# A change to a kernel

A Trainium2 kernel in raw Bass. Each change is traced through the code before it is run; then its result is given, and at the end why.

## The inputs

From the reference program:

~~~python
D_MODEL = 1024
BATCH = 1
SEQ = 128
DEPTH = 4
DEC_BATCH = 1
DEC_SEQ = 512
PAST_LEN = 128
GRID_W = 64
N_MIXERS = 3
N_ATTN_LAYERS = (DEPTH + 2) // 3
N_RWKV_LAYERS = (DEPTH + 1) // 3
N_POOL_LAYERS = DEPTH // 3
MLA_HEADS = 16
Q_LORA_RANK = 384
KV_LORA_RANK = 256
QK_NOPE_DIM = 64
QK_ROPE_DIM = 32
V_HEAD_DIM = 64
ROPE_THETA = 10000.0
Q_BLOCK = 128
RWKV_HEAD = 64
RWKV_HEADS = D_MODEL // RWKV_HEAD
DECAY_LORA = 64
AAA_LORA = 64
GATE_LORA = 128
RWKV_GN_EPS = 64e-5
POOL_WINDOWS = (2, 4, 8, 16)
POOL_GROUP = D_MODEL // len(POOL_WINDOWS)
D_FF = -(-8 * D_MODEL // (3 * 256)) * 256
ALPHA = (2 * DEPTH) ** 0.25
BETA = (8 * DEPTH) ** -0.25
LN_EPS = 1e-5
RMS_EPS = 1e-6
kernel_name = 'hybrid_mla_rwkv7_pool_diffusion_step'
~~~

The reference program's inputs, by name, type and shape:

~~~text
x_prompt: float32 [1, 128, 1024]
x_sample: float32 [1, 512, 1024]
cache_ckv: float32 [1, 2, 128, 256]
cache_kpe: float32 [1, 2, 128, 32]
state_wkv: float32 [1, 1, 2, 16, 64, 64]
c: float32 [1, 1024]
c_ctx: float32 [1024]
ada_w: float32 [4, 1024, 6144]
ada_b: float32 [4, 6144]
ln_g: float32 [4, 2, 1024]
ln_b: float32 [4, 2, 1024]
ffn_wg: float32 [4, 1024, 2816]
ffn_wu: float32 [4, 1024, 2816]
ffn_wd: float32 [4, 2816, 1024]
mla_wq_a: float32 [2, 1024, 384]
mla_q_norm: float32 [2, 384]
mla_wq_b: float32 [2, 384, 1536]
mla_wkv_a: float32 [2, 1024, 288]
mla_kv_norm: float32 [2, 256]
mla_wkv_b: float32 [2, 256, 2048]
mla_wo: float32 [2, 1024, 1024]
rwkv_mu: float32 [1, 6, 1024]
rwkv_wr: float32 [1, 1024, 1024]
rwkv_wk: float32 [1, 1024, 1024]
rwkv_wv: float32 [1, 1024, 1024]
rwkv_w0: float32 [1, 2, 1024]
rwkv_w1: float32 [1, 2, 1024, 64]
rwkv_w2: float32 [1, 2, 64, 1024]
rwkv_a0: float32 [1, 2, 1024]
rwkv_a1: float32 [1, 2, 1024, 64]
rwkv_a2: float32 [1, 2, 64, 1024]
rwkv_g1: float32 [1, 1024, 128]
rwkv_g2: float32 [1, 128, 1024]
rwkv_k_k: float32 [1, 1024]
rwkv_k_a: float32 [1, 1024]
rwkv_r_k: float32 [1, 16, 64]
rwkv_lnx_g: float32 [1, 1024]
rwkv_lnx_b: float32 [1, 1024]
rwkv_wo: float32 [1, 1024, 1024]
pool_w: float32 [1, 4, 256, 256]
pool_scale: float32 [1, 1024]
~~~

## The kernel

This version passes the check below. Parts that the changes do not touch are left out, as marked.

~~~python
from collections import namedtuple
from contextlib import ExitStack
import numpy as np
import concourse.bass as bass
from concourse import mybir
F32 = mybir.dt.float32
F32R = mybir.dt.float32r
U32 = mybir.dt.uint32
ALU = mybir.AluOpType
ACT = mybir.ActivationFunctionType
AX = mybir.AxisListType
P = 128
D = 1024
KD = D // P
TS, TP = 512, 128
T = TS + TP
HT = T // 2
DEPTH = 4
PAST = 128
GRID_W = 64
HEADS = 16
# ... lines 22 to 31 left out
NCH = TS // P + 1
KEYS = PAST + T
OUT_BUFFERS = 4
CH = 8
RAW, RS = 3, 4
MIXER = [i % 3 for i in range(DEPTH)]
ADA_SLOTS, ADA_SPLITS = 4, 3
ADA_UNITS = 24
# ... lines 40 to 48 stand in the diff
USED_BASE = [LATE_STEPS + _n for _n in UNIT_BASE]
RED_BASE = [ADA_LATE + _n // 2 for _n in UNIT_BASE]
_UP = {**{_f: (_f,) for _f in range(10)}, **{_f: (_f + 2,) for _f in range(12, 20)}}
# ... lines 52 to 60 left out
CK = 64
NC = T // CK
# ... lines 63 to 73 left out
C_MLA_IN, C_MLA_V, C_MLA_HEADS, C_OUT = 6, 2, HEADS // 2, KD
C_RWKV_LORA, C_RWKV_UP, C_RWKV_RKV = 3, 5, 24
C_POOL = 2
HEADS_AT = C_MLA_IN + C_MLA_V
HEADS_AHEAD = 2
BLOCKS = 10
C_FFN = (NF * 2 * KD + NF * KD) // CH
C_MIX = [C_MLA_IN + C_MLA_V + C_MLA_HEADS + C_OUT, C_RWKV_LORA + C_RWKV_UP + C_RWKV_RKV + C_OUT, C_POOL]
# ... lines 82 to 84 left out
NCHUNK = LAYER_BASE[-1]
# ... lines 86 to 93 left out
class Chain:
    def __init__(self, eng, sem):
        self.eng, self.sem, self.n, self.loop = eng, sem, 0, None
    def enter(self, i, per):
        self.loop, self.start = (i, per), self.n
    def leave(self, iters):
        i, per = self.loop
        assert self.n - self.start == per, (self.n - self.start, per)
        self.n, self.loop = self.start + per * iters, None
    def __call__(self, ins):
        self.n += 1
        ins.then_inc(self.sem, 1)
        self.eng.wait_ge(self.sem, self.n if self.loop is None else self.loop[0] * self.loop[1] + self.n)
# ... lines 107 to 119 left out
FILLS = (("z0", -2), ("z1", -2), ("A0", 2), ("A1", 2), ("A2", 2), ("bonus", 2), ("norm", 3), ("spread0", 3), ("spread1", 3),
         ("V", 1), ("W", 1), ("X", 1))
OPENING = {-1: (("A0", 2), ("A1", 2), ("A2", 2), ("V", 1), ("W", 1), ("X", 1)),
# ... lines 123 to 126 left out
MLA_IN = (3, 4, 5, 0, 1, 2)
# ... lines 128 to 133 left out
def rwkv_chunks():
# ... lines 135 to 161 left out
    for t0 in range(0, len(tiles), CH):
        runs = []
        for c, k in tiles[t0:t0 + CH]:
# ... lines 165 to 170 left out
class Weights:
# ... lines 172 to 176 left out
    def leave(self, iters):
        i, per = self.loop
        assert self.tile - self.start == per * CH
        self.tile, self.loop = self.start + per * iters * CH, None
    def next(self, n=1):
        c, k = divmod(self.tile, CH)
# ... lines 183 to 193 left out
def build(nc, a, o):
    ctx = ExitStack()
    with ctx:
        def sb(name, shape, dt=F32, st=None):
            return (st or ctx).enter_context(nc.sbuf_tensor(name, shape, dt))
        def sem(name):
            return ctx.enter_context(nc.semaphore(name))
# ... lines 201 to 203 left out
        raw = sb("w_raw", [P, RAW, CH * P])
# ... lines 205 to 209 left out
        sc_c = sb("silu_c", [P, KD, 2])
# ... lines 211 to 227 left out
        PIECES = ((0, 0, HT, 0), (1, 0, TS - HT, 0), (1, TS - HT, HT, 1))
        w_land = [sem(f"w_land{i}") for i in range(RAW)]
        w_split = sem("w_split")
        w_hi_done = sem("w_hi_done")
        w_used = sem("w_used")
        w_part = [sem(f"w_part{i}") for i in range(RAW)]
        chain_dve, chain_act, chain_pool = sem("chain_dve"), sem("chain_act"), sem("chain_pool")
        stage_end = sem("stage_end")
# ... lines 236 to 242 stand in the diff
            pass
        def scope(fill):
            m = M()
            with ExitStack() as st:
                fill(m, lambda n, s, dt=F32: sb(n, s, dt, st))
            return m
        def f_ada(m, g):
            m.rows = g("ada_rows", [4, 6 * D])
            m.hi, m.lo = ([g(f"ada_{n}{i}", [P, 4, 512], F32R) for i in range(ADA_SPLITS)] for n in ("hi", "lo"))
            m.ring = [g(f"ada_ring{i}", [P, 4, 512]) for i in range(ADA_SLOTS)]
        def f_late(m, g):
# ... lines 254 to 261 stand in the diff
                m.t32 = g(f"f_t32{L}", [P, 2, T])
                m.part, m.owed = m.t32[:, 0, 0:ADA_UNITS // 2 * 32], m.t32[:, 1, 0:OWED // 2 * 32]
                m.sil, m.a32 = g(f"f_sil{L}", [P, 2, T]), g(f"f_a32{L}", [P, 2, T])
                m.ahi, m.alo = g(f"f_ahi{L}", [P, FHALF[0], T], F32R), g(f"f_alo{L}", [P, FHALF[0], T], F32R)
                m.unit = [g(f"f_unit{L}{i}", [P, 4, 512]) for i in range(2)]
                m.acc = g(f"f_acc{L}", [P, 2, 512])
            return f
        def f_ln(t):
            def f(m, g):
                g(f"ln_gap{t}", [P, (KD if t % 2 else 2 * KD) * T])
                m.X, m.S = g(f"ln_X{t}", [P, 3, T]), g(f"ln_S{t}", [P, 5, T])
                m.diag = [m.X[:, n, :] for n in range(2)]
            return f
        def f_mla(L):
            def f(m, g):
# ... lines 277 to 280 left out
                m.khi, m.klo = g(f"m_khi{L}", [P, 2, KEYS], F32R), g(f"m_klo{L}", [P, 2, KEYS], F32R)
                m.K = g(f"m_K{L}", [P, 2, KEYS])
                m.V = g(f"m_V{L}", [P, 6, D])
                with ExitStack() as e:
                    h = lambda n, s, dt=F32: sb(n, s, dt, e)
                    m.q32 = h(f"m_q32{L}", [P, 3, T])
                    m.c32 = h(f"m_c32{L}", [P, 2, KEYS])
# ... lines 288 to 293 left out
                m.O = g(f"m_O{L}", [P, T])
                m.diag = g(f"m_diag{L}", [P, BLOCKS, P])
                m.neg = g(f"m_neg{L}", [P, 2])
# ... lines 297 to 303 stand in the diff
            m.hset = [(g(f"r_hhi{i}", [P, KD, T], F32R), g(f"r_hlo{i}", [P, KD, T], F32R)) for i in range(2)]
            m.t32 = g("r_t32", [P, 2, T])
            m.xx = g("r_xx", [P, KD, T])
            m.o32 = g("r_o32", [P, OUT_BUFFERS, T])
            m.act32 = g("r_act", [P, T])
        def f_rwb(m, g):
# ... lines 310 to 313 left out
            flat = lambda t: t.rearrange("p a t -> p (a t)").rearrange("p (c a t) -> p c a t", c=NC, a=2)
            m.AR, m.BT, m.KT = ([None] * 3 for _ in range(3))
            m.AR[0] = [flat(x[:, 2 * d:2 * d + 2, :]) for d in range(2)]
# ... lines 317 to 366 left out
            m.hp = g("p_hp", [P, 2, T + 64])
            m.b = g("p_b", [P, 2, T + 64])
            m.cnt = g("p_cnt", [P, 4, T])
# ... lines 370 to 376 stand in the diff
        m_rwa, m_rwc, m_pool = scope(f_rwa), scope(f_rwc), scope(f_pool)
        r_d = nc.dram_tensor("r_scratch", (KD, P, T), F32, kind="Internal").ap()
        k_d = nc.dram_tensor("k_scratch", (KD, P, T), F32, kind="Internal").ap()
        v_d = nc.dram_tensor("v_scratch", (NCH, P, D), F32, kind="Internal").ap()
# ... lines 381 to 386 left out
        def sems(tag, names):
            return namedtuple("Sems", names)(*[sem(f"{tag}_{n}") for n in names.split()])
# ... lines 389 to 395 left out
        q_ln = uses("ln", dict(ksum=1, d=2, sh=KD - 2, sq=KD, cp=2, red=4, acc=2, tr=4, rd=1, var=1, sd=1, diag=2, bc=2, cen=KD, nrm=KD), 2 * DEPTH)
        ln_fin = sem("ln_fin")
        q_ffn = uses("ffn", dict(xa=KD, mm=NF, sil=NF, act=NF, hi=NF, lo=NF, down=2 * KD, upd=2 * KD), DEPTH)
        q_out = uses("out", dict(mm=KD, upd=KD), DEPTH)
        q_mla = dict(zip(m_mla, uses("mla", dict(
            tab=112, in_mm=6, in_ev=5, kr=1, st=2, rot=1, sums=2, v_mm=12, v_ev=12, head_mm=24, q_ev=16, sc=80, nmax=80, pexp=80, tr=80,
            pta=80, ptd=72, av=40, oev=16, diag=80, ohi=16, olo=16, cd=3, rsd=2, hi2=2, kc=1, klo=1, rec=40), len(m_mla))))
        q_rwa = sems("rwa", "val hi lo mm ev hid hidlo st xs")
        s_rst = [sem(f"rwa_store{i}") for i in range(OUT_BUFFERS)]
        q_rwb = sems("rwb", "const ready ld ldr ldv ldg scan kys ex e0 ka kksq spr til prod filled emptied ast ald inv xst xld "
                            "sc msk tk bk r rev u uev ds S0 S1 first y yev tsum tmu cen tsq tvar rsd trc zt zst sst vb st zlo back")
        s_zld = sem("rwb_zload")
# ... lines 408 to 417 left out
        def _(sp):
# ... lines 419 to 424 left out
            def stream(first, last):
                n = first
                while n < last:
                    loops = (last - n) // RAW
                    if n >= RAW and n % RAW == 0 and loops > 1:
                        with sp.Fori(0, loops) as i:
                            for u in range(RAW):
                                chunk(u, n, a["w"][i * RAW + (n + u)], i * RAW + (n + u - RAW + 1))
                        n += loops * RAW
                    else:
                        chunk(n % RAW, n, a["w"][n], n - RAW + 1 if n >= RAW else None)
                        n += 1
            def pieces(first, order, n0=0, n1=None):
                for n, runs in enumerate(order[n0:n1], first + n0):
                    if n >= RAW:
                        sp.wait_ge(w_split, n - RAW + 1)
                    k = 0
                    for c, k0, count in runs:
                        sp.dma_start(raw[:, n % RAW, k * P:(k + count) * P], a["w"][first + c][:, k0 * P:(k0 + count) * P]
                                     ).then_inc(w_part[n % RAW] if k else w_land[n % RAW], 16)
                        k += count
            def heads(L):
# ... lines 447 to 463 left out
                def values(j):
# ... lines 465 to 470 left out
                    for h in range(2):
                        n0 = j * P + 64 * h
                        sp.dma_start(m.v[b][HALF[h], :, :], v_d.rearrange("c (f t) n -> t (c f) n", f=2)[:, :, n0:n0 + CK]).then_inc(q.ldv, 16)
                        sp.dma_start(m.S0[b][HALF[h], :, :], a["s0"][j][HALF[h], :, HALF[h]]).then_inc(q.ldv, 16)
# ... lines 475 to 498 left out
                def inverses_in(j):
# ... lines 500 to 502 left out
                    if j >= 1:
                        sp.wait_ge(q.emptied, FILL["X", j - 1])
# ... lines 505 to 514 left out
                pieces(first, order, len(order) - 2, len(order) - 1)
# ... lines 516 to 523 left out
                pieces(first, order, len(order) - 1)
                for i in spans():
# ... lines 526 to 550 left out
                    if i == -2:
                        receptances(1)
                        stream(first + len(order), first + len(order) + RAW)
# ... lines 554 to 556 left out
            src = a["ada_w"][0].rearrange("(k p) n -> p k n", p=P)
            for u in range(ADA_FIRST):
                slot = u % ADA_SLOTS
                if u >= ADA_SLOTS:
                    sp.wait_ge(ada_lo, u - ADA_SLOTS + 1)
                sp.dma_start(m_ada.ring[slot][:, :, :],
                             src[:, 4 * (u % 2):4 * (u % 2) + 4, (u // 2) * 512:(u // 2 + 1) * 512]
# ... lines 564 to 578 stand in the diff
                    pieces(LAYER_BASE[L], rwkv_chunks(), 0, -2)
# ... lines 580 to 593 stand in the diff
                    pieces(LAYER_BASE[L], [[(c, 0, CH)] for c in MLA_IN])
                    stream(LAYER_BASE[L] + C_MLA_IN, LAYER_BASE[L + 1])
                else:
                    stream(LAYER_BASE[L], LAYER_BASE[L + 1])
        @block.gpsimd
        def _(pool):
            def split(raw_slot, slot, land, used, n1):
# ... lines 601 to 604 left out
                pool.wait_ge(w_hi_done, n1)
                half = CH * P // 2
                nc.gpsimd.tensor_tensor(wlo[:, slot, 0:half], raw[:, raw_slot, 0:half], whi[:, slot, 0:half].bitcast(F32),
# ... lines 608 to 619 stand in the diff
                def keys(j):
                    if j:
                        pool.wait_ge(q.emptied, FILL["bonus", j - 1])
# ... lines 623 to 647 left out
                def product(j):
# ... lines 649 to 669 left out
                for i in spans():
                    if 0 <= i + 2 < PAIRS:
                        scaled(i + 2, 0)
                        scaled(i + 2, 1)
                        product(i + 2)
# ... lines 675 to 683 left out
                stream(heads_at, heads_at + 2)
                pool.wait_ge(q.y, 10 * PAIRS)
                pool.wait_ge(q.emptied, FILL["bonus", FINAL])
                v = m.v[FINAL % 3]
# ... lines 688 to 696 stand in the diff
                    pool.wait_ge(q.rec, q.at.rec + 5 * j + u // 2 + 1)
# ... lines 698 to 710 stand in the diff
            heads_at = LAYER_BASE[mixed] + C_RWKV_LORA + C_RWKV_UP + C_RWKV_RKV
            stream(0, HEADS_AT + HEADS_AHEAD)
            attention(0)
            stream(HEADS_AT + HEADS_AHEAD + HEADS // 2, LAYER_BASE[mixed])
            landed, order = [0] * RAW, rwkv_chunks()
            def rwkv_pieces(n0, n1):
                for n, runs in enumerate(order[n0:n1], LAYER_BASE[mixed] + n0):
# ... lines 718 to 727 left out
            stream(heads_at + 2, LAYER_BASE[pooled] + RS)
            pool.wait_ge(pooled_tiles.val, pooled_tiles.at.val + KD)
            stream(LAYER_BASE[pooled] + RS, LAYER_BASE[again] + HEADS_AT + HEADS_AHEAD)
            attention(again)
            stream(LAYER_BASE[again] + HEADS_AT + HEADS_AHEAD + HEADS // 2, NCHUNK)
        @block.tensor
        def _(pe):
# ... lines 735 to 752 left out
            def ada():
                m = m_ada
                def turned_rows(cb):
                    pe.wait_ge(ada_row, cb + 1)
                    for n in range(4 * cb, 4 * cb + 4):
                        mm(ps[:, 6, 2 * n:2 * n + 2], m.rows[0:4, n * P:(n + 1) * P], fold, start=True, stop=True)
                for cb in range(ADA_FIRST // 2):
                    if cb >= 2:
                        pe.wait_ge(ada_row, cb - 1)
                    for kh in range(2):
                        unit = 2 * cb + kh
                        pe.wait_ge(ada_lo, unit + 1)
                        hi, lo = m.hi[unit % ADA_SPLITS], m.lo[unit % ADA_SPLITS]
                        for n, r in enumerate((hi, lo)):
                            for k in range(4):
                                last = mm(ps[0:4, 4 + cb % 2, :], sc_hl[:, 4 * kh + k, :], r[:, k, :],
                                          start=kh == 0 and n == 0 and k == 0, stop=kh == 1 and n == 1 and k == 3)
                        last.then_inc(ada_mm, 1)
                    if cb >= 2:
                        turned_rows(cb - 2)
                turned_rows(ADA_FIRST // 2 - 2)
                turned_rows(ADA_FIRST // 2 - 1)
                end()
                end()
            def twins(KT, hi, lo, pairs, ready, highs):
                chunks = [W.next(CH) for _ in pairs]
# ... lines 779 to 799 left out
            def selected(sums, n, b=2):
                part = sums.rearrange("p (c d t r) -> p c t d r", c=n, d=2, r=4)
# ... lines 802 to 804 left out
            def unit_sums(L):
                pe.wait_ge(unit_red, RED_BASE[L] + UNITS_OF[L] // 2)
                selected(m_ffn[L].part, ADA_UNITS // 2).then_inc(unit_sum, 1)
# ... lines 808 to 818 left out
            def totals(t, upd, at):
                m, q = m_ln[t], q_ln[t]
                pe.wait_ge(q.sh, q.at.sh + KD - 2)
                pe.wait_ge(q.acc, q.at.acc + 1)
                turned(t, m.S[:, 0, :], 2)
                pe.wait_ge(q.acc, q.at.acc + 2)
# ... lines 825 to 843 left out
            def ffn(L):
                m, q = m_ffn[L], q_ffn[L]
                f0, dn = 0, 0
                for nf in FHALF:
# ... lines 848 to 862 left out
                    for c in range(KD):
                        if c == 1:
                            pe.wait_ge(q.act, q.at.act + f0)
                        if L == 0 and f0 < NF and c == 1:
                            pe.wait_ge(unit_red, ADA_LATE + OWED // 2)
                            selected(m.owed, OWED // 2, 6).then_inc(unit_sum, 1)
# ... lines 869 to 895 left out
            def mla(L):
                m, q = m_mla[L], q_mla[L]
                if L:
                    for last in twins(KD, lambda k: m.hhi[:, k, :], lambda k: m.hlo[:, k, :], (0, 1), splits(q_split[2 * L]), (q_split[2 * L].hi, q_split[2 * L].at.hi)):
                        last.then_inc(q.in_mm, 1)
                for p in range(2 if L else 0, 4):
                    panel(KD, lambda k: m.hhi[:, k, :], lambda k: m.hlo[:, k, :], p,
                          None if p else splits(q_split[2 * L])).then_inc(q.in_mm, 1)
# ... lines 904 to 914 left out
                for p in range(4, 6):
                    b = 2 * p - 7
                    pe.wait_ge(q.in_ev, q.at.in_ev + p - 2)
                    panel(KD, lambda k: m.hhi[:, k, :], lambda k: m.hlo[:, k, :], b).then_inc(q.in_mm, 1)
# ... lines 919 to 1034 left out
                if L == 0:
                    pe.wait_ge(unit_red, ADA_LATE)
                    selected(m.part[:, :], ADA_LATE, 4).then_inc(unit_sum, 1)
# ... lines 1038 to 1041 left out
            def rwkv(L):
# ... lines 1043 to 1104 left out
                def scores(j, s):
# ... lines 1106 to 1111 left out
                    for d in range(2):
                        c = at(d, s)
                        t0, o0 = c * CK, 3 * CK * d
# ... lines 1115 to 1121 left out
                def turn_keys(j, s):
                    g, b = 10 * j + s, j % 3
                    wait(q.bk, g)
                    for d in range(2):
                        t0 = at(d, s) * CK
# ... lines 1127 to 1167 left out
                def solve(j, s):
                    g = 10 * j + s
                    if s == 0:
                        pe.wait_ge(q.emptied, FILL["X", j])
# ... lines 1172 to 1223 left out
                def corner(j, name):
                    X, A = m.XF[j % 2], m.stage[j % 2]
# ... lines 1226 to 1395 left out
        def _(act):
# ... lines 1397 to 1399 left out
            def ada():
                m = m_ada
                for u in range(ADA_FIRST + 3):
                    if u < ADA_FIRST:
                        act.wait_ge(ada_land[u % ADA_SLOTS], 16 * (u // ADA_SLOTS + 1))
                        if u >= ADA_SPLITS:
                            act.wait_ge(ada_mm, u - ADA_SPLITS + 1)
                        nc.scalar.copy(m.hi[u % ADA_SPLITS][:, :, :], m.ring[u % ADA_SLOTS][:, :, :]).then_inc(ada_hi, 1)
                    if u >= 4 and u % 2 == 0:
                        cb = u // 2 - 2
                        act.wait_ge(ada_mm, 2 * cb + 2)
                        nc.scalar.copy(m.rows[0:4, cb * 512:(cb + 1) * 512], ps[0:4, 4 + cb % 2, :]).then_inc(ada_row, 1)
# ... lines 1412 to 1414 left out
            def load_unit(L, h):
                if h >= 2:
                    act.wait_ge(unit_used, USED_BASE[L] + h - 1)
# ... lines 1418 to 1436 left out
            def squares(t, upd, at):
                m, q = m_ln[t], q_ln[t]
                af(warm, eps[:, 3:4], ACT.Sqrt, bias=eps[:, 3:4])
                for c in range(KD):
# ... lines 1441 to 1444 left out
                    if c in (4, 5):
                        nc.scalar.copy(m.X[:, c - 3, :], x[:, c, :]).then_inc(q.cp, 1)
# ... lines 1447 to 1482 left out
            def mla(L):
                m, q = m_mla[L], q_mla[L]
                jj = L // 3
                if L:
                    split_h(2 * L, x, lambda kt, cd: (hmix[:, 0, kt, cd:cd + 1], hmix[:, 1, kt, cd:cd + 1]), m.t32, m.hhi,
                            q_ln[2 * L - 1])
                else:
                    split_h(2 * L, x, lambda kt, cd: (mods[0][:, KD + kt, cd:cd + 1], mods[0][:, kt, cd:cd + 1]), m.t32, m.hhi)
# ... lines 1491 to 1495 left out
                for kt in range(2):
                    act.wait_ge(q.in_mm, q.at.in_mm + kt + 1)
                    nc.scalar.copy(halves(m.c32[:, kt, PAST:KEYS]), pair(kt)).then_inc(q.in_ev, 1)
                    act.wait_ge(q.in_ev, q.at.in_ev + kt + 1)
                    last = af(m.sq[:, kt, :], m.c32[:, kt, PAST:KEYS], ACT.Square)
                last.then_inc(q.st, 1)
                act.wait_ge(q.in_mm, q.at.in_mm + 4)
# ... lines 1503 to 1510 left out
                act.wait_ge(q.cd, q.at.cd + 2)
                nc.scalar.copy(m.khi[:, :, :], m.c32[:, :, :]).then_inc(q.hi2, 1)
                act.dma_start(o["ckv"][jj], m.c32[:, :, PAST + TS:KEYS]).then_inc(outs_done, 16)
                act.dma_start(o["kpe"][jj], m.kraw[0:32, TS:T]).then_inc(outs_done, 16)
                af(m.sq[:, 0, :], m.q32[:, 0, :], ACT.Square)
                for kt in range(1, 3):
                    act.wait_ge(q.in_mm, q.at.in_mm + kt + 4)
# ... lines 1518 to 1530 left out
                act.wait_ge(q.cd, q.at.cd + 3)
# ... lines 1532 to 1536 left out
                def expanded(j):
                    act.wait_ge(q.head_mm, q.at.head_mm + 3 * j + 1)
                    nc.scalar.copy(m.K[64:128, 1, :].rearrange("p (h t) -> p h t", h=2), ps[64:128, 0:2, 0:KEYS // 2]).then_inc(q.pta, 1)
# ... lines 1540 to 1552 left out
                    nc.scalar.copy(dst, ps[:, 5 if u < 8 else 4, 0:P]).then_inc(q.pta, 1)
                def hi_part(j, n):
                    t0, t1 = ((0, TS), (TS, T))[n]
                    act.wait_ge(q.oev, q.at.oev + 2 * j + n + 1)
# ... lines 1557 to 1564 stand in the diff
                    if j:
                        hi_part(j - 1, 1)
                    exponential(j, 1)
# ... lines 1568 to 1573 left out
            def rwkv(L):
# ... lines 1575 to 1579 left out
                for kt in range(KD):
# ... lines 1581 to 1587 left out
                    for cd, (t0, t1) in enumerate(((0, TS), (TS, T))):
                        last = af(x[:, kt, t0:t1], x[:, kt, t0:t1], ACT.Identity,
                                  bias=hmix[:, 1, kt, cd:cd + 1], scale=hmix[:, 0, kt, cd:cd + 1])
# ... lines 1591 to 1926 left out
            nc.scalar.copy(sc_hi[:, :, :], sc_c[:, :, :]).then_inc(s_init, 1)
# ... lines 1928 to 1938 left out
        def _(dve):
            end = Ends(dve)
            ch = Chain(dve, chain_dve)
            tt, ts, stt, cp = nc.vector.tensor_tensor, nc.vector.tensor_scalar, nc.vector.scalar_tensor_tensor, nc.vector.tensor_copy
            def ada():
                m = m_ada
                for u in range(ADA_FIRST):
                    dve.wait_ge(ada_hi, u + 1)
                    tt(m.lo[u % ADA_SPLITS][:, :, :], m.ring[u % ADA_SLOTS][:, :, :], m.hi[u % ADA_SPLITS][:, :, :].bitcast(F32),
                       ALU.subtract).then_inc(ada_lo, 1)
# ... lines 1949 to 1975 left out
            def unit_step(L, h):
# ... lines 1977 to 1980 left out
                acc, unit = m.acc, m.unit[h % 2]
                for k in range(4):
                    for cd in range(2):
                        by = sc_c[:, 4 * kh + k, cd:cd + 1]
# ... lines 1985 to 1990 left out
                last.then_inc(unit_used, 1)
                dve.wait_ge(unit_used, USED_BASE[L] + h + 1)
                if kh:
                    flat = acc.rearrange("p d n -> p (d n)")
                    out = m.owed[:, 32 * c:32 * c + 32] if h < owed else m.part[:, 32 * c - 16 * owed:32 * c - 16 * owed + 32]
                    nc.vector.tensor_reduce(out, flat.rearrange("p (b x) -> p b x", x=32), AX.X, ALU.add, apply_transpose=True).then_inc(unit_red, 1)
                    dve.wait_ge(unit_red, RED_BASE[L] + c + 1)
# ... lines 1998 to 2018 left out
            def sums(t, c, upd, at):
# ... lines 2020 to 2026 left out
                elif c == 3:
                    dve.wait_ge(q.d, q.at.d + 2)
                    dve.wait_ge(upd, at + 4)
                    add(m.X[:, 0, :], x[:, 0:4, :]).then_inc(q.red, 1)
# ... lines 2031 to 2033 left out
                elif c == 5:
                    dve.wait_ge(q.red, q.at.red + 2)
                    dve.wait_ge(q.cp, q.at.cp + 2)
                    add(m.S[:, 0, :], m.X[:, :, :]).then_inc(q.red, 1)
                    dve.wait_ge(q.sq, q.at.sq + 6)
                    add(m.S[:, 1, :], m.S[:, 2:5, :]).then_inc(q.red, 1)
                elif c == 6:
                    dve.wait_ge(q.red, q.at.red + 4)
                    dve.wait_ge(upd, at + 7)
                    tt(m.S[:, 0, :], m.S[:, 0, :], x[:, 6, :], ALU.add).then_inc(q.acc, 1)
                    dve.wait_ge(q.sq, q.at.sq + 7)
                    tt(m.S[:, 1, :], m.S[:, 1, :], m.S[:, 2, :], ALU.add).then_inc(q.acc, 1)
            def scales(t):
# ... lines 2047 to 2064 left out
                stt(cols[:, 5, :], cols[:, 4, :], 1.0 / D, cols[:, 2, :], ALU.mult, ALU.add).then_inc(q.var, 1)
# ... lines 2066 to 2069 left out
            def normalise(t, step, ahead=2):
# ... lines 2071 to 2078 left out
                for k in range(KD):
# ... lines 2080 to 2083 left out
                    step(k)
            def norm_and_split(t, t32, hhi, hlo, affine=True):
# ... lines 2086 to 2097 left out
                for kt in range(KD):
                    last = ts(x[:, kt, :], x[:, kt, :], lna[:, t % 2, 0, kt:kt + 1], lna[:, t % 2, 1, kt:kt + 1], ALU.mult, ALU.add)
                ch(last)
            def ffn(L):
# ... lines 2102 to 2106 left out
                for nf in FHALF:
# ... lines 2108 to 2119 left out
                    if L == 0 and f0 < NF:
                        dve.wait_ge(unit_sum, 2)
                        ch(cp(mods[0][:, 40:48, :], ps[:, 6, HT:HT + 16].rearrange("p (t c) -> p t c", c=2)))
                        shifted(0, 40, 48)
                    for c in range(KD):
# ... lines 2125 to 2127 left out
                        if ahead and f0 == NF and c == 4:
                            dve.wait_ge(unit_sum, L + 3)
# ... lines 2130 to 2152 left out
            def mla(L):
                m, q = m_mla[L], q_mla[L]
                jj = L // 3
                qn = C("qn").rearrange("p (l k) -> p l k", l=2)[:, jj, :]
                kvn = C("kvn").rearrange("p (l k) -> p l k", l=2)[:, jj, :]
                if L:
# ... lines 2159 to 2167 stand in the diff
                    c = m.c32[:, kt, PAST:KEYS]
# ... lines 2169 to 2174 stand in the diff
                for kt in range(3):
                    c = m.q32[:, kt, :]
                    last = stt(c, c, qn[:, kt:kt + 1], m.rs[:, 0, :], ALU.mult, ALU.mult)
                last.then_inc(q.cd, 1)
# ... lines 2179 to 2181 left out
                def expanded(j):
                    dve.wait_ge(q.head_mm, q.at.head_mm + 3 * j + 1)
                    cp(m.K[0:64, 0, :].rearrange("p (h t) -> p h t", h=2), ps[0:64, 0:2, 0:KEYS // 2])
# ... lines 2185 to 2187 left out
                def output(j, n):
                    t0, t1 = ((0, TS), (TS, T))[n]
# ... lines 2190 to 2192 left out
                    ch(cp(m.O[:, t0:t1], ps[:, 7, 0:t1 - t0]))
                    tt(m.O[:, t0:t1], ps[:, 6, 0:t1 - t0], m.O[:, t0:t1], ALU.mult).then_inc(q.oev, 1)
                def maximum(j, u):
                    g, b = BLOCKS * j + u, 2 * (u % 2)
                    dve.wait_ge(q.sc, q.at.sc + g + 1)
                    s, over = (ps[:, b:b + 2, 0:HT], AX.XY) if u < 8 else (ps[:, b, 0:P], AX.X)
                    ch(nc.vector.tensor_reduce(m.mx[:, u % 2:u % 2 + 1], s, over, ALU.max))
                    ts(m.neg[:, u % 2:u % 2 + 1], m.mx[:, u % 2:u % 2 + 1], -SM_SCALE, None, ALU.mult).then_inc(q.nmax, 1)
                def turned(j, u):
                    g = 5 * j + u // 2
                    dve.wait_ge(q.tr, q.at.tr + BLOCKS * j + u + 1)
                    if g >= 2:
# ... lines 2205 to 2227 stand in the diff
                for j in range(HEADS // 2):
                    expanded(j)
                    queries(j, 0)
# ... lines 2231 to 2235 left out
                        output(j - 1, 1)
                    maximum(j, 1)
                    for u in range(8):
                        turned(j, u)
# ... lines 2240 to 2250 stand in the diff
                output(HEADS // 2 - 1, 1)
                if L == 0:
                    dve.wait_ge(unit_sum, 1)
                    ch(cp(mods[0][:, 16:40, :], ps[:, 4, HT:HT + 8 * ADA_LATE].rearrange("p (t c) -> p t c", c=2)))
                    modulation(0, 16, 40)
                out_proj(L, mods[L % 2][:, 2 * KD:3 * KD, :])
            def rwkv(L):
                m, q = m_rwa, q_rwa
                def neighbours(kt):
# ... lines 2260 to 2262 left out
                    cp(xx[:, TS - 1:TS + 1], h[:, TS - 2:TS + 2:3])
                    for t0, t1 in ((0, TS), (TS, T)):
                        last = tt(xx[:, t0 + 1:t1 - 1], h[:, t0:t1 - 2], h[:, t0 + 2:t1], ALU.add)
                    ch(last)
                    ch(stt(xx, xx, 0.5, h, ALU.mult, ALU.subtract))
                ORDER = (0, 1, 4, 5, 2, 3)
                def lo_part(n):
                    idx, kt = divmod(n, KD)
                    dve.wait_ge(q.hi, n + 1)
                    hi, lo = m.hset[HSET[idx]]
                    tt(lo[:, kt, :], m.t32[:, kt % 2, :], hi[:, kt, :].bitcast(F32), ALU.subtract).then_inc(q.lo, 1)
# ... lines 2274 to 2277 left out
                def body(idx, kt):
# ... lines 2279 to 2281 left out
                    if idx >= 2 and kt == 0:
                        lo_part(n - 1)
# ... lines 2284 to 2286 left out
                    stt(m.t32[:, kt % 2, :], m.xx[:, kt, :], mu_c[:, ORDER[idx], kt:kt + 1], x[:, kt, :],
                        ALU.mult, ALU.add).then_inc(q.val, 1)
                    if n >= 1 and not (idx >= 2 and kt == 0):
                        lo_part(n - 1)
# ... lines 2291 to 2300 left out
                lo_part(6 * KD - 1)
                m, q = m_rwb, q_rwb
                SS = (q.S0, q.S1)
                flat = lambda t: t.rearrange("p c t -> p (c t)")
                dve.wait_ge(q_rwa.mm, DOWNS)
                ts(m.cols[:, :], rwp[:, :, 5], -1.0, 1.0, ALU.mult, ALU.add).then_inc(q.ready, 1)
# ... lines 2307 to 2325 left out
                def scan(j):
# ... lines 2327 to 2329 left out
                    for d in range(2):
                        nc.vector.tensor_tensor_scan(flat(m.PS[:, d, :, :]), flat(m.keep[:, :, :]), flat(m.LW[:, d, :, :]), 0.0, ALU.mult, ALU.add).then_inc(q.scan, 1)
# ... lines 2332 to 2350 left out
                def mean(j):
                    dve.wait_ge(q.tsum, j + 1)
                    ch(nc.vector.tensor_reduce(m.mu[:, :], m.ys[:, :, :], AX.X, ALU.add))
                    ts(m.mu[:, :], m.mu[:, :], 1.0 / 64, None, ALU.mult).then_inc(q.tmu, 1)
                def variance(j):
                    dve.wait_ge(q.tsq, j + 1)
                    nc.vector.tensor_reduce(m.var[:, :], m.y2[:, :, :], AX.X, ALU.add).then_inc(q.tvar, 1)
# ... lines 2358 to 2369 left out
                def lo_part(kt):
                    dve.wait_ge(q.st, kt + 1)
                    tt(m_rwc.hlo[:, kt, :], m_rwc.z32[:, kt, :], m_rwc.hhi[:, kt, :].bitcast(F32), ALU.subtract).then_inc(q.zlo, 1)
                def final_norm(j):
# ... lines 2374 to 2383 left out
                    nc.vector.tensor_reduce(m.var[:, :], y2, AX.X, ALU.add).then_inc(q.tvar, 1)
# ... lines 2385 to 2516 left out
            def pooling(L):
# ... lines 2518 to 2520 left out
                def lo_part(kt):
                    dve.wait_ge(qq.hi, qq.at.hi + kt + 1)
                    tt(m.hlo[:, kt, :], m.t32[:, kt % 2, :], m.hhi[:, kt, :].bitcast(F32), ALU.subtract).then_inc(qq.lo, 1)
# ... lines 2524 to 2646 left out
    for L in range(DEPTH):
# ... lines 2648 to 2704 left out
def kernel(**inputs):
# ... lines 2706 to 2711 left out
    stream = np.empty((NCHUNK, P, CH, P), np.float32)
# ... lines 2713 to 2717 left out
    parts = dict(
# ... lines 2719 to 2726 left out
    s0 = w["state_wkv"][0, 0].reshape(2, KD, 2, 64, 64)
# ... lines 2728 to 2730 left out
    arrays = dict(
# ... lines 2732 to 2734 left out
        s0=s0b,
# ... lines 2736 to 2754 left out
~~~

## The check

Each version is built for the chip and then run in the instruction-level simulator with its race detector on. The run must end, and the outputs must be finite and agree with the reference within bounds. A version can fail by a data race, a semaphore race, a deadlock, NaN or inf, wrong values, a read of memory that it has not written, or a refusal by the build. The simulator fills memory that was never written with NaN and refuses most reads of bytes that still belong to an earlier tile. The race detector takes semaphore waits and drains, with what follows from them, as order. Queue order serves between TensorE's matmuls and transposes, except in the row-tile case below; on another engine it does not order a compute instruction's write after an earlier compute instruction's read, whatever the distance. It also counts as data races, when nothing orders them, two engines on one PSUM bank and 32-partition quadrant, reads included; two matmuls from different row tiles of one tiling mode into one bank and quadrant; and two Pool instructions in which different Q7 cores both read or both write the same 16 partitions, the cores being counted from each operand's start partition. A wait on an engine's compute instruction covers its earlier compute instructions. Most reads of SBUF or PSUM bytes last written under another tensor's name are refused, padding included.

## Change 1, to the kernel above

~~~diff
--- before.py
+++ after.py
@@ -40,9 +40,12 @@
 UNIT = 4 * 512
 ADA_FIRST = 8
 ADA_LATE = 6
-LATE_STEPS = KD * ADA_LATE
-LATE_BUFFERS = 3
+EARLY = 2
+LATE_STEPS = KD * EARLY
+PAIR_STEPS = KD * (ADA_LATE - EARLY)
 LATE_PAIR = 7
+PER_PAIR = 5
+LATE_TOTAL = {(1, 7): 2, (3, 1): 3, (4, 7): 4, (6, 3): 5}
 OWED = 4
 UNITS_OF = [ADA_UNITS + OWED] + [ADA_UNITS] * (DEPTH - 2)
 UNIT_BASE = [sum(UNITS_OF[:_l]) for _l in range(DEPTH - 1)]
@@ -236,7 +239,7 @@
         s_init, s_const, s_x = sem("s_init"), sem("s_const"), sem("s_x")
         ada_land = [sem(f"ada_land{i}") for i in range(ADA_SLOTS)]
         unit_land = [sem(f"unit_land{i}") for i in range(2)]
-        unit_used, unit_red, unit_sum = sem("unit_used"), sem("unit_red"), sem("unit_sum")
+        unit_used, unit_red, unit_sum, late_used = sem("unit_used"), sem("unit_red"), sem("unit_sum"), sem("late_used")
         ada_mm, ada_row, ada_hi, ada_lo = sem("ada_mm"), sem("ada_row"), sem("ada_hi"), sem("ada_lo")
         outs_done = sem("outs_done")
         class M:
@@ -254,8 +257,13 @@
             g("late_gap0", [P, 6 * T])
             m.acc = [g("late_acc0", [P, 2, 512])]
             g("late_gap1", [P, 2 * T - 1024 + 6 * T])
-            m.step = [g(f"late_step{i}", [P, 512]) for i in range(LATE_BUFFERS)]
+            m.step = [g(f"late_step{n}", [P, 512]) for n in range(2)]
+            m.product = g("late_product", [P, 512])
             m.acc.append(g("late_acc1", [P, 2, 512]))
+        def f_early(m, g):
+            g("early_gap", [P, 20 * T + 3 * T + P + 6 * T + 6 * KEYS + 3 * D - 2 * T])
+            m.step = [g(f"early_step{n}", [P, 512]) for n in range(4)]
+            m.acc = g("early_acc", [P, 2, 512])
         def f_ffn(L):
             def f(m, g):
                 m.hhi, m.hlo = g(f"f_hhi{L}", [P, KD, T], F32R), g(f"f_hlo{L}", [P, KD, T], F32R)
@@ -297,7 +305,9 @@
                 m.total = g(f"m_total{L}", [P, BLOCKS])
                 m.rc = g(f"m_rc{L}", [P, BLOCKS])
                 m.mx = g(f"m_mx{L}", [P, 2])
-                m.part = g(f"m_part{L}", [P, 32 * ADA_LATE]) if L == 0 else None
+                if L == 0:
+                    g("m_tail", [P, 208])
+                    m.part = g("m_part", [P, 32 * ADA_LATE])
             return f
         def f_rwa(m, g):
             m.hid = {k: (g(f"r_{k}hi", [P, T], F32R), g(f"r_{k}lo", [P, T], F32R)) for k in "wag"}
@@ -370,7 +380,7 @@
         m_rwb = scope(f_rwb)
         whi = sb("w_hi", [P, RS, CH * P], F32R)
         wlo = sb("w_lo", [P, RS, CH * P], F32R)
-        m_ada, m_late = scope(f_ada), scope(f_late)
+        m_ada, m_early, m_late = scope(f_ada), scope(f_early), scope(f_late)
         m_ffn = [scope(f_ffn(L)) for L in range(DEPTH)]
         m_ln = [scope(f_ln(t)) for t in range(2 * DEPTH)]
         m_mla = {L: scope(f_mla(L)) for L in range(DEPTH) if MIXER[L] == 0}
@@ -564,15 +574,25 @@
                              ).then_inc(ada_land[slot], 16)
             pieces(0, [[(c, 0, CH)] for c in MLA_IN], 0, 1)
             sp.dma_start(x[:, :, :], a["x"].rearrange("k p t -> p k t")).then_inc(s_x, 16)
+            def early_step(s):
+                c, k = divmod(s, KD)
+                if s == 0:
+                    sp.wait_ge(ada_lo, ADA_FIRST)
+                if s >= 4:
+                    sp.wait_ge(unit_used, s - 3)
+                cb = c + ADA_FIRST // 2
+                sp.dma_start(m_early.step[s % 4][:, :], a["ada_w"][0][k * P:(k + 1) * P, cb * 512:(cb + 1) * 512]
+                             ).then_inc(ada_land[s % 4], 16)
             def late_step(s):
                 c, k = divmod(s, KD)
                 if s == 0:
                     sp.wait_ge(q_mla[0].in_mm, q_mla[0].at.in_mm + C_MLA_IN)
-                if s >= LATE_BUFFERS:
-                    sp.wait_ge(unit_used, s - LATE_BUFFERS + 1)
-                cb = c + ADA_FIRST // 2
-                sp.dma_start(m_late.step[s % LATE_BUFFERS][:, :], a["ada_w"][0][k * P:(k + 1) * P, cb * 512:(cb + 1) * 512]
-                             ).then_inc(ada_land[s % LATE_BUFFERS], 16)
+                    sp.wait_ge(unit_used, LATE_STEPS)
+                if s >= 2:
+                    sp.wait_ge(late_used, s - 1)
+                cb = c + EARLY + ADA_FIRST // 2
+                sp.dma_start(m_late.step[s % 2][:, :], a["ada_w"][0][k * P:(k + 1) * P, cb * 512:(cb + 1) * 512]
+                             ).then_inc(ada_land[s % 2], 16)
             for L in range(DEPTH):
                 if MIXER[L] == 1:
                     held = LAYER_BASE[L] + C_RWKV_LORA + C_RWKV_UP + C_RWKV_RKV + RAW
@@ -580,14 +600,21 @@
                     heads(L)
                     stream(held, LAYER_BASE[L + 1])
                 elif L == 0:
-                    pieces(0, [[(c, 0, CH)] for c in MLA_IN], 1)
+                    pieces(0, [[(c, 0, CH)] for c in MLA_IN], 1, 3)
+                    for s in range(4):
+                        early_step(s)
+                    pieces(0, [[(c, 0, CH)] for c in MLA_IN], 3)
                     n = HEADS_AT + HEADS_AHEAD + RAW
-                    stream(C_MLA_IN, n)
-                    for s in range(LATE_BUFFERS):
+                    stream(C_MLA_IN, HEADS_AT + 1)
+                    for i, (s0, s1) in enumerate(((4, 7), (7, 11), (11, 13), (13, LATE_STEPS))):
+                        for s in range(s0, s1):
+                            early_step(s)
+                        stream(HEADS_AT + 1 + i, HEADS_AT + 2 + i)
+                    for s in range(2):
                         late_step(s)
                     for j in range(LATE_PAIR):
                         stream(n + j, n + j + 1)
-                        for s in range(LATE_PAIR * j + LATE_BUFFERS, min(LATE_PAIR * (j + 1) + LATE_BUFFERS, LATE_STEPS)):
+                        for s in range(PER_PAIR * j + 2, min(PER_PAIR * (j + 1) + 2, PAIR_STEPS)):
                             late_step(s)
                     stream(n + LATE_PAIR, LAYER_BASE[1])
                 elif MIXER[L] == 0:
@@ -608,12 +635,13 @@
                                         ALU.subtract)
                 nc.gpsimd.tensor_tensor(wlo[:, slot, half:], raw[:, raw_slot, half:], whi[:, slot, half:].bitcast(F32),
                                         ALU.subtract).then_inc(w_split, 1)
+            late_chain = Chain(pool, chain_pool)
             def stream(first, last):
                 for n in range(first, last):
                     split(n % RAW, n % RS, 16 * (n // RAW + 1), n - RS + 1 if n >= RS else None, n + 1)
             def heads():
                 m, q = m_rwb, q_rwb
-                ch = Chain(pool, chain_pool)
+                ch = late_chain
                 tt = nc.gpsimd.tensor_tensor
                 c3 = lambda t: t.rearrange("p (c t) -> p c t", c=NC)
                 CC = [P, NC, CK]
@@ -688,9 +716,11 @@
                 tt(v[:, :, :], v[:, :, :], m.bon[FINAL % 4][:, :].unsqueeze(2).to_broadcast(CC), ALU.mult).then_inc(q.vb, 1)
             def attention(L):
                 m, q = m_mla[L], q_mla[L]
+                ch = late_chain
                 chunk = LAYER_BASE[L] + HEADS_AT + HEADS_AHEAD
-                def lo_part(j):
-                    for n, (t0, t1) in enumerate(((0, TS), (TS, T))):
+                def lo_part(j, parts=(0, 1)):
+                    for n in parts:
+                        t0, t1 = ((0, TS), (TS, T))[n]
                         pool.wait_ge(q.ohi, q.at.ohi + 2 * j + n + 1)
                         nc.gpsimd.tensor_tensor(m.hlo[:, j, t0:t1], m.O[:, t0:t1], m.hhi[:, j, t0:t1].bitcast(F32), ALU.subtract).then_inc(q.olo, 1)
                 def diagonal(j, u):
@@ -698,13 +728,39 @@
                     if j:
                         pool.wait_ge(q.av, q.at.av + 5 * j - (1 if u < 8 else 0))
                     nc.gpsimd.tensor_tensor(m.diag[:, u, :], ident, m.rc[:, u:u + 1].to_broadcast([P, P]), ALU.mult).then_inc(q.diag, 1)
+                def late_step(s):
+                    c, k = divmod(s, KD)
+                    pool.wait_ge(ada_land[s % 2], 16 * (ADA_FIRST // ADA_SLOTS + LATE_STEPS // 4 + s // 2 + 1))
+                    if k == 0 and c >= 2:
+                        pool.wait_ge(unit_red, EARLY + c - 1)
+                    if s == 0:
+                        pool.wait_ge(q.in_mm, q.at.in_mm + C_MLA_IN)
+                    step, acc, product = m_late.step[s % 2], m_late.acc[c % 2], m_late.product
+                    for cd in range(2):
+                        by = sc_c[:, k, cd:cd + 1]
+                        if k == 0:
+                            last = nc.gpsimd.tensor_scalar(acc[:, cd, :], step[:, :], by, None, ALU.mult)
+                        else:
+                            ch(nc.gpsimd.tensor_scalar(product[:, :], step[:, :], by, None, ALU.mult))
+                            last = nc.gpsimd.tensor_tensor(acc[:, cd, :], acc[:, cd, :], product[:, :], ALU.add)
+                            if cd == 0:
+                                ch(last)
+                    last.then_inc(late_used, 1)
+                    pool.wait_ge(late_used, s + 1)
+                def late_steps(j, n0, n1):
+                    if L == 0 and j < LATE_PAIR:
+                        for s in range(PER_PAIR * j + n0, min(PER_PAIR * j + n1, PAIR_STEPS)):
+                            late_step(s)
                 for j in range(HEADS // 2):
-                    if L == 0 and j == LATE_PAIR:
-                        pool.wait_ge(unit_used, LATE_STEPS)
+                    late_steps(j, 0, 2)
                     if j:
-                        lo_part(j - 1)
+                        lo_part(j - 1, (0,))
                     stream(chunk + j, chunk + j + 1)
+                    if j:
+                        lo_part(j - 1, (1,))
                     for u in range(BLOCKS):
+                        if u in (0, 2, 4):
+                            late_steps(j, 2 + u // 2, 3 + u // 2)
                         diagonal(j, u)
                 lo_part(HEADS // 2 - 1)
             mixed = MIXER.index(1)
@@ -1557,8 +1613,8 @@
                     nc.scalar.copy(m.hhi[:, j, t0:t1], m.O[:, t0:t1]).then_inc(q.ohi, 1)
                 for j in range(HEADS // 2):
                     expanded(j)
-                    if L == 0 and j == 7:
-                        act.wait_ge(unit_red, ADA_LATE - 1)
+                    if L == 0 and j == LATE_PAIR:
+                        act.wait_ge(unit_red, ADA_LATE)
                     if j:
                         hi_part(j - 1, 0)
                     exponential(j, 0)
@@ -2159,9 +2215,32 @@
                     norm_and_split(2 * L - 1, m.t32, m.hhi, m.hlo)
                 else:
                     split_lo(2 * L, m.t32, m.hhi, m.hlo)
+                def late_total(c):
+                    if c >= EARLY:
+                        dve.wait_ge(late_used, KD * (c - EARLY + 1))
+                    acc = m_late.acc[c % 2] if c >= EARLY else m_early.acc
+                    flat = acc.rearrange("p d n -> p (d n)").rearrange("p (b x) -> p b x", x=32)
+                    nc.vector.tensor_reduce(m.part[:, 32 * c:32 * c + 32], flat, AX.X, ALU.add, apply_transpose=True).then_inc(unit_red, 1)
+                def early_steps(s0, s1):
+                    for s in range(s0, s1) if L == 0 else ():
+                        c, k = divmod(s, KD)
+                        dve.wait_ge(ada_land[s % 4], 16 * (ADA_FIRST // ADA_SLOTS + s // 4 + 1))
+                        for cd in range(2):
+                            by, acc = sc_c[:, k, cd:cd + 1], m_early.acc[:, cd, :]
+                            if k:
+                                last = stt(acc, m_early.step[s % 4][:, :], by, acc, ALU.mult, ALU.add)
+                            else:
+                                last = ts(acc, m_early.step[s % 4][:, :], by, None, ALU.mult)
+                        last.then_inc(unit_used, 1)
+                        dve.wait_ge(unit_used, s + 1)
+                        if k == KD - 1:
+                            late_total(c)
+                            dve.wait_ge(unit_red, c + 1)
+                early_steps(0, 8)
                 dve.wait_ge(q.tab, q.at.tab + 16 * 7)
                 dve.wait_ge(q.in_mm, q.at.in_mm + 3)
                 tt(halves(m.kraw[:, :]), pair(2), halves(m.tab[:, 2, :]), ALU.mult).then_inc(q.kr, 1)
+                early_steps(8, 11)
                 dve.wait_ge(q.rsd, q.at.rsd + 1)
                 ch(nc.vector.reciprocal(m.rs[:, 1, :], m.rs[:, 1, :]))
                 for kt in range(2):
@@ -2169,6 +2248,7 @@
                     stt(c, c, kvn[:, kt:kt + 1], m.rs[:, 1, :], ALU.mult, ALU.mult).then_inc(q.cd, 1)
                 dve.wait_ge(q.hi2, q.at.hi2 + 1)
                 tt(m.klo[:, :, :], m.c32[:, :, :], m.khi[:, :, :].bitcast(F32), ALU.subtract).then_inc(q.klo, 1)
+                early_steps(11, LATE_STEPS)
                 dve.wait_ge(q.rsd, q.at.rsd + 2)
                 dve.wait_ge(q.in_ev, q.at.in_ev + 5)
                 ch(nc.vector.reciprocal(m.rs[:, 0, :], m.rs[:, 0, :]))
@@ -2205,23 +2285,6 @@
                         dve.wait_ge(q.av, q.at.av + g - 1)
                     b, n = (4, 512) if u < 8 else (5, P)
                     cp(m.pt[:, g % 2, u % 2, 0:n], ps[:, b, 0:n]).then_inc(q.ptd, 1)
-                def late_step(s):
-                    c, k = divmod(s, KD)
-                    dve.wait_ge(ada_land[s % LATE_BUFFERS], 16 * (ADA_FIRST // ADA_SLOTS + s // LATE_BUFFERS + 1))
-                    if k == 0 and c >= 2:
-                        dve.wait_ge(unit_red, c - 1)
-                    step, acc = m_late.step[s % LATE_BUFFERS], m_late.acc[c % 2]
-                    for cd in range(2):
-                        by = sc_c[:, k, cd:cd + 1]
-                        if k:
-                            last = nc.vector.scalar_tensor_tensor(acc[:, cd, :], step[:, :], by, acc[:, cd, :], ALU.mult, ALU.add)
-                        else:
-                            last = nc.vector.tensor_scalar(acc[:, cd, :], step[:, :], by, None, ALU.mult)
-                    last.then_inc(unit_used, 1)
-                    dve.wait_ge(unit_used, s + 1)
-                def late_total(c):
-                    flat = m_late.acc[c % 2].rearrange("p d n -> p (d n)").rearrange("p (b x) -> p b x", x=32)
-                    nc.vector.tensor_reduce(m.part[:, 32 * c:32 * c + 32], flat, AX.X, ALU.add, apply_transpose=True).then_inc(unit_red, 1)
                 def reciprocals(j, qt):
                     dve.wait_ge(q.pexp, q.at.pexp + BLOCKS * j + 2 * qt + 2)
                     nc.vector.reciprocal(m.rc[:, 2 * qt:2 * qt + 2], m.total[:, 2 * qt:2 * qt + 2]).then_inc(q.rec, 1)
@@ -2240,11 +2303,8 @@
                         maximum(j, u + 2)
                         if u % 2:
                             reciprocals(j, u // 2)
-                        s = LATE_PAIR * j + u
-                        if L == 0 and u < LATE_PAIR and s < LATE_STEPS:
-                            late_step(s)
-                            if s % KD == KD - 1:
-                                late_total(s // KD)
+                        if L == 0 and (j, u) in LATE_TOTAL:
+                            late_total(LATE_TOTAL[j, u])
                     turned(j, 9)
                     reciprocals(j, 4)
                 output(HEADS // 2 - 1, 0)
~~~

### Trace

1. The hunks, in order:
- Constants: EARLY = 2, LATE_STEPS = 16, PAIR_STEPS = 32, PER_PAIR = 5, and the table LATE_TOTAL.
- A new semaphore, `late_used`.
- f_late: two steps, a product and acc1 in place of three steps and acc1. f_early: four steps and an acc behind a gap.
- f_mla: `m_tail` before `m_part`.
- SP: early_step, late_step and a new interleaving with the weight stream.
- Pool: one shared Chain, late steps as multiply and add, lo_part cut in two.
- ScalarE: the pair-7 wait rises to ADA_LATE.
- VectorE: early steps in the preamble; the late steps go; totals are taken at LATE_TOTAL.

2. Totals of the counters. Early steps add 16 to `unit_used`, which equals LATE_STEPS, so USED_BASE still starts at the right number. `unit_red` gets 2 early and 4 late increments, 6 = ADA_LATE, so RED_BASE and the TensorE wait for ADA_LATE keep their meaning.

3. Is `ada_land` sound with two phases on it? After ada each of four slots stands at 32. Early step s waits 16*(2 + s//4 + 1): 48 for s=0, 96 for s=15. Late step s waits 16*(2+4+s//2+1): 112 for s=0 on slot 0, 352 for s=31 on slot 1. SP issues late step 0 only after `unit_used` 16, when VectorE has met every early landing. Step s then waits `late_used` s-1, so one DMA per semaphore is in flight. The Trainium skill's page on DMA asks for one semaphore per in-flight slot, and that holds. Early reuse: step 4 waits `unit_used` 1, the release of step 0. That closes.

4. Can SP and VectorE block each other in the preamble? SP order: early 0-3, pieces 3-5, stream 6-8, early 4-6, chunk 9, early 7-10, chunk 10, early 11-12, chunk 11, early 13-15, chunk 12. `early_steps(0, 8)` precedes `q.kr`, so it needs step 7 and hence chunk 9: `w_split` 7. Split 6 needs `w_used` 3, the fourth panel, which TensorE reaches in its first range of four. `early_steps(8, 11)` needs nothing more. Steps 13-15 need chunk 11: `w_split` 9, and split 8 needs `w_used` 5, panel p=5, which waits `in_ev` 3 from ScalarE. By then VectorE has given `q.kr`, `q.cd` and `q.klo`. No printed cycle; lines 904-914 are left out.

5. Late steps against the stream. n = 8+2+3 = 13. Pair j uses steps 5j to 5j+4. SP issues 0 and 1 first, and after chunk 13+j it issues 5j+2 to 5j+6. Chunk 13+j waits for split 10+j. On Pool, pair 3 runs steps 15, 16, then splits chunk 13, then runs 17, 18, 19 at u=0, 2, 4. Steps 15 and 16 were issued in SP's j=2 (12 to 16), and 17 only needs the split just done. At the end, j=5 issues 27-31, and Pool uses 30, 31 at pair 6. The order holds at each trip.

6. Totals against Pool. Total 2 at (1,7) needs `late_used` 8: step 7, pair 1, u=0. Total 3 at (3,1) needs step 15, the start of pair 3. Total 4 at (4,7) needs step 23, pair 4, u=2, after diagonals 0 and 1, whose reciprocals VectorE gave at u=1. Total 5 at (6,3) needs step 31, the second step of pair 6. In reverse, step 16 waits `unit_red` 3, given at (1,7), and step 24 waits 4, given at (3,1). Before step 7 Pool passes lo_part(0, (1,)), needing output(0, 1), which VectorE does before maximum(1, 1). No cycle. Parity agrees: global c and local c-2 share c % 2.

7. Pool hazards. The product multiply, the add of cd=0 and the next multiply each go through `ch`; the last add gets `late_used` and a wait. For k=0 both accs are covered by that wait. GpSimd operands are all SBUF and fp32, over 128 partitions from start 0. The Trainium skill's GPSIMD page warns that program order does not order the Q7 cores; waits stand between dependent steps here. `heads` reuses the same Chain object, so counts continue from the attention's value instead of colliding at 1.

8. Late memory over live mla memory. acc0 is at 6T = 3840, steps at 14T = 8960 and 9472, product 9984, acc1 10496 to 18T, the same span as before. Pool waits `in_mm` 6 before its first write, and SP does before the first DMA. Was the removed Pool wait at pair 7 needed? Pool itself now makes the steps and waits `late_used` 32 before lo_part(6). ScalarE writes hhi row 6 after `unit_red` 6. Both close.

9. Early memory. The gap is 27T+P+6*KEYS+3D = 17280+128+4608+3072 = 25088; steps run to 27136, acc to 28160. ada's rows, hi and lo end at 18432 and its ring at 26624, so only ring slot 3 is shared. SP waits `ada_lo` 8, which follows ScalarE's copy and VectorE's read of that slot.

10. What of mla lies there? A layout with V ending at 28160 would put early on V blocks 3-5. Those blocks must not be written before VectorE ends step 15. `q.klo` is given before `early_steps(11, LATE_STEPS)`, so value matmuls might run by then. ScalarE waits `q.cd` 3, which VectorE gives after all early steps, but the V evacuation is in left-out lines. If it follows that wait it is ordered; the printed lines do not settle this.

11. `m_part` is now written at early step 7, while q32 and c32 are live. The 208 words of `m_tail` stand between it and O, diag and the columns. Padding columns to 8 words gives 640+1280+48+208 = 2176, a round boundary, which suits the end of the temporary region. Lines 288-293 are left out. Names match: VectorE writes part, TensorE reads part.

12. VectorE early chain: each step waits `unit_used` s+1, and total c waits `unit_red` c+1 before acc is rewritten. Closed.

13. No printed line gives a failure. The riskiest access is the early DMA and acc over memory that mla uses later; `q.cd` 3, given after all early steps, is the line likely to order it. Forecast: a pass, with a race over that region as the residual risk.

Verdict before the run: it passes the check (chance of passing: 69 in 100).

### Result

The version passed the check.

## Why change 1 passed

A near version failed with a semaphore race:

~~~text
SemaphoreRace: SP (I-119) increments semaphore 116:ada_land0 from 96 to 112 and is not ordered after DVE (I-35295)'s wait for it >= 96, which can be met by SP (I-107) (incremented it to 96) and also by this update: on hardware the wait may pass after either.
~~~

From that version to this one:

~~~diff
--- before.py
+++ after.py
@@ -588,4 +588,5 @@
                 if s == 0:
                     sp.wait_ge(q_mla[0].in_mm, q_mla[0].at.in_mm + C_MLA_IN)
+                    sp.wait_ge(unit_used, LATE_STEPS)
                 if s >= 2:
                     sp.wait_ge(late_used, s - 1)
~~~

The change reuses `ada_land` for two phases, and that is where a near version broke. The ada phase leaves each slot at 32. Early steps 0, 4, 8 and 12 raise `ada_land0` to 48, 64, 80 and 96, and VectorE waits for 96 at step 12. Late step 0 then raises the same semaphore from 96 to 112.

In the near version the only wait of late step 0 itself was `in_mm` at `C_MLA_IN`. That is TensorE progress and shows neither that VectorE had passed its wait nor that the increments this wait counts had been made. SP's earlier waits on `unit_used` reach only 12, at early step 15, which covers steps 0 to 11 and not step 12. The message gives exactly this pair of values: I-119 goes 96 to 112 and is not ordered after VectorE's wait for 96. I-119 is likely late step 0 and I-107 likely early step 12.

The added `sp.wait_ge(unit_used, LATE_STEPS)` waits for 16. VectorE gives the sixteenth increment only after the wait for step 15, so all its early waits are past, those of slot 1 too. From late step 2 on, the steps are held by `late_used`, one DMA per semaphore at a time.

The rule comes from the message: a further increment that could also meet a wait must be ordered after that wait or after the increments that the wait counted. The Trainium skill's DMA page gives the reason on the chip: engine completions of a second DMA in flight can fill the first one's count.

The trace in hindsight. The forecast was right. Step 3 decided it: it counts 96 for early s=15 and 112 for late s=0, and quotes the order "only after `unit_used` 16, when VectorE has met every early landing". That is the line the near version lacked. Step 13 ranks the early memory as the riskiest access, while the near run broke at the semaphore.

Steps 10 and 11 rested on left-out lines: the layout of V and the tail before `m_part`. The pass settles for the checker that the reuse of that memory is ordered and that `m_part` holds no live bytes; it does not show which line orders it. It also settles the SP, Pool and VectorE cycles that steps 4 to 6 traced without the left-out lines.

To carry over. When a second phase of DMAs reuses landing semaphores from a first, check that its first DMA on each is issued only after the consumer's last wait on it, or after the increments which that wait counted. A counter the consumer itself raises after that wait gives this; another engine's progress does so only if it follows one of the two.
